# A change to a kernel

A Trainium2 kernel in Tile. Each change is traced through the code before it is run; then its result is given, and at the end why.

## The inputs

From the reference program:

~~~python
D_MODEL = 1024
BATCH = 1
SEQ = 256
DEPTH = 2
N_A_LAYERS = DEPTH // 2
N_B_LAYERS = DEPTH - N_A_LAYERS
N_DENSE = (DEPTH + 1) // 2
N_MOE = DEPTH // 2
CONV_K = 31
N_HEADS = 16
HEAD_DIM = D_MODEL // N_HEADS
MOBA_BLOCK = 256
MOBA_TOPK = 3
Q_CHUNK = 32
D_FF = ((8 * D_MODEL // 3 + 255) // 256) * 256
N_EXPERTS = 8
TOP_K_EXPERTS = 2
D_FF_EXPERT = 7 * D_MODEL // 2
ALPHA = (2.0 * DEPTH) ** 0.25
BETA = (8.0 * DEPTH) ** -0.25
LN_EPS = 1e-5
NEG_INF = -1e30
ADA_INIT = 0.5
kernel_name = "yoco_conformer_moba_deepnorm_moe"
_drawn_inputs = setup_inputs
def setup_inputs(seed: int = 0) -> dict:
    key = jax.random.key(seed)
    ks = jax.random.split(key, 32)
    D = D_MODEL
    def nrm(k, shape, std):
        return jax.random.normal(k, shape, dtype=jnp.float32) * std
    return {
        "x": nrm(ks[0], (BATCH, SEQ, D), 1.0),
        "c": nrm(ks[1], (BATCH, D), 1.0),
        "ada_w": nrm(ks[2], (DEPTH, D, 6 * D), ADA_INIT * D ** -0.5),
        "ada_b": nrm(ks[3], (DEPTH, 6 * D), 0.01),
        "ln_g": 1.0 + nrm(ks[4], (DEPTH, 2, D), 0.05),
        "ln_b": nrm(ks[5], (DEPTH, 2, D), 0.01),
        "conv_in_w": nrm(ks[6], (N_A_LAYERS, D, 2 * D), D ** -0.5),
        "conv_in_b": nrm(ks[7], (N_A_LAYERS, 2 * D), 0.01),
        "conv_dw_w": nrm(ks[8], (N_A_LAYERS, CONV_K, D), CONV_K ** -0.5),
        "conv_dw_b": nrm(ks[9], (N_A_LAYERS, D), 0.01),
        "conv_norm_g": 1.0 + nrm(ks[10], (N_A_LAYERS, D), 0.05),
        "conv_norm_b": nrm(ks[11], (N_A_LAYERS, D), 0.01),
        "conv_out_w": nrm(ks[12], (N_A_LAYERS, D, D), BETA * D ** -0.5),
        "conv_out_b": nrm(ks[13], (N_A_LAYERS, D), 0.01),
        "kv_ada_w": nrm(ks[14], (D, 2 * D), ADA_INIT * D ** -0.5),
        "kv_ada_b": nrm(ks[15], (2 * D,), 0.01),
        "w_kv": nrm(ks[16], (D, 2 * D), D ** -0.5),
        "w_q": nrm(ks[17], (N_B_LAYERS, D, D), D ** -0.5),
        "w_o": nrm(ks[18], (N_B_LAYERS, D, D), BETA * D ** -0.5),
        "ffn_w13": nrm(ks[19], (N_DENSE, D, 2 * D_FF), D ** -0.5),
        "ffn_w2": nrm(ks[20], (N_DENSE, D_FF, D), BETA * D_FF ** -0.5),
        "router_w": nrm(ks[21], (N_MOE, D, N_EXPERTS), D ** -0.5),
        "router_b": nrm(ks[22], (N_MOE, N_EXPERTS), 0.01),
        "moe_w13": nrm(ks[23], (N_MOE, N_EXPERTS, D, 2 * D_FF_EXPERT), D ** -0.5),
        "moe_w2": nrm(ks[24], (N_MOE, N_EXPERTS, D_FF_EXPERT, D), BETA * D_FF_EXPERT ** -0.5),
    }
def setup_inputs(seed=0):
    import zlib
    import numpy as np
    out = dict(_drawn_inputs(seed))
    spreads = {}
    factors = {'ada_b': 3.382,
     'conv_in_b': 5.185,
     'conv_dw_b': 4.795,
     'conv_norm_g': 2.732,
     'conv_norm_b': 20.804,
     'conv_out_b': 3.24,
     'kv_ada_b': 5.922,
     'router_b': 3.058}
    for name, (base, spread) in spreads.items():
        noise = np.random.default_rng([zlib.crc32(name.encode()), seed]).standard_normal(out[name].shape)
        drawn = base * np.exp(spread * noise) if base else spread * noise
        out[name] = jnp.asarray(drawn.astype(out[name].dtype))
    for name, factor in factors.items():
        out[name] = (out[name] * factor).astype(out[name].dtype)
    return out
~~~

## The kernel

This version passes the check below. Parts that the changes do not touch are left out, as marked.

~~~python
import math
from contextlib import ExitStack
import numpy as np
import concourse.bass as bass
import concourse.tile as tile
from concourse import mybir
from concourse.masks import make_identity
from concourse._compat import with_exitstack
F32 = mybir.dt.float32
F32R = mybir.dt.float32r
I32 = mybir.dt.int32
U32 = mybir.dt.uint32
AF = mybir.ActivationFunctionType
ALU = mybir.AluOpType
AX = mybir.AxisListType
P = 128
D = 1024
KB = D // P
S = 256
NT = S // P
CK = 31
H = 16
DH = 64
FF = 2816
NE = 8
FE = 3584
CAP = 128
ALPHA = (2.0 * 2) ** 0.25
EPS = 1e-5
SLOPES = [2.0 ** (-8.0 * (h + 1) / H) for h in range(H)]
MASKED = 2.56e32
_INS = ["x", "c", "ada_w", "ada_b", "ln_g", "ln_b", "conv_in_w", "conv_in_b", "conv_dw_w", "conv_dw_b",
        "conv_norm_g", "conv_norm_b", "conv_out_w", "conv_out_b", "kv_ada_w", "kv_ada_b", "w_kv", "w_q",
        "w_o", "ffn_w13", "ffn_w2", "router_w", "router_b", "moe_w13", "moe_w2"]
CONV_VECTOR = (((0, 0, CK), (2, 0, CK)), ((4, 0, CK), (5, 16, CK)))
CONV_POOL = ((1, 0, CK), (3, 0, CK), (5, 0, 16))
CONV_TENSOR = (6, 7)
@with_exitstack
def build(ctx: ExitStack, tc: tile.TileContext, a: dict, dbg: dict | None = None):
    nc = tc.nc
    cpool = ctx.enter_context(tc.tile_pool(name="cpool", bufs=1))
    wraw = ctx.enter_context(tc.tile_pool(name="wraw", bufs=6))
    wsp = ctx.enter_context(tc.tile_pool(name="wsp", bufs=3))
    act = ctx.enter_context(tc.tile_pool(name="act", bufs=1))
    tmp = ctx.enter_context(tc.tile_pool(name="tmp", bufs=2))
    small = ctx.enter_context(tc.tile_pool(name="small", bufs=2))
    psum = ctx.enter_context(tc.tile_pool(name="psum", bufs=4, space=bass.MemoryType.PSUM))
    def dump(name, ap):
        if dbg is not None and name in dbg:
            nc.sync.dma_start(dbg[name], ap)
    def after(*ins):
        stack = ExitStack()
        for i in ins:
            stack.enter_context(tc.issue_after(i.ins))
        return stack
    def mmps(name):
        return psum.tile([P, 512], F32, tag="mm", name=name, bufs=3)
    def accps(name):
        return psum.tile([P, 512], F32, tag="acc", name=name)
    def sideps(name):
        return psum.tile([P, 512], F32, tag="side", name=name, bufs=1)
    crows = small.tile([KB, P], F32, tag="crows", name="crows", bufs=1)
    nc.sync.dma_start(crows[:], a["c"][0].rearrange("(k p) -> k p", p=P))
    ident = cpool.tile([P, P], F32, name="ident")
    make_identity(nc, ident)
    ones = cpool.tile([P, P], F32, name="ones")
    nc.gpsimd.memset(ones[:], 1.0)
    ps = mmps("ps_c")
    nc.tensor.transpose(ps[:, :KB], crows[:], ident[:KB, :KB])
    cact = cpool.tile([P, KB], F32, name="cact")
    nc.scalar.activation(cact[:], ps[:, :KB], AF.Sigmoid)
    nc.vector.tensor_tensor(cact[:], cact[:], ps[:, :KB], op=ALU.mult)
    crep = cpool.tile([P, KB, 32], F32, name="crep")
    nc.vector.tensor_copy(crep[:], cact[:, :, None].to_broadcast([P, KB, 32]))
    C_IN_B, C_DW_B, C_NG, C_NB, C_LNG, C_LNB = 0, 16, 24, 32, 40, 72
    xtm = act.tile([P, NT, D], F32, tag="xtm", name="xtm")
    def columns():
        nc.sync.dma_start(xtm[:], a["x"][0].rearrange("(t p) d -> p t d", p=P))
        rows = tmp.tile([104, P], F32, tag="h32", name="rows")
# ... lines 80 to 86 left out
        dwrows = tmp.tile([124, 2, P], F32, tag="g32", name="dwrows")
        nc.sync.dma_start(dwrows[:], a["conv_dw_w"][0].rearrange("j (k p) -> (j k) p", p=P)
                            .rearrange("(u r) p -> r u p", u=2))
        cols = cpool.tile([P, 104], F32, name="cols")
        ps = mmps("ps_cols")
        nc.tensor.transpose(ps[:, :104], rows[:], ident[:104, :104])
        nc.vector.tensor_copy(cols[:], ps[:, :104])
        dwT = cpool.tile([P, CK * KB], F32, name="dwT")
        ps = mmps("ps_dw")
        for u in range(2):
            nc.tensor.transpose(ps[:, u * 124:(u + 1) * 124], dwrows[:, u, :], ident[:124, :124])
        nc.vector.tensor_copy(dwT[:], ps[:, :248])
        xT = act.tile([P, KB, S], F32, tag="big0", name="xT")
        for q in range(KB // 2):
            ps = mmps(f"x_tr{q}")
            for j in range(2):
                for t in range(NT):
                    k = 2 * q + j
                    nc.tensor.transpose(ps[:, j * S + t * P:j * S + (t + 1) * P], xtm[:, t, k * P:(k + 1) * P], ident[:])
            nc.scalar.activation(xT[:, 2 * q:2 * q + 2, :].rearrange("p k s -> p (k s)"), ps[:], AF.Copy)
        return cols, dwT, xT
    spare = {"e2_0_256": ("cd", 4), "eu0_1024_0": ("cd", 4), "eu0_1024_1": ("xtm", 1)}
    def load(src, shape, name):
        if name in spare:
            tag, bufs = spare.pop(name)
            t = act.tile([P] + list(shape), F32, tag=tag, name=name, bufs=bufs)
        else:
            t = wraw.tile([P] + list(shape), F32, tag="raw", name=name)
        nc.sync.dma_start(t[:], src)
        return t
    last_split, last_mm, last_norm = [], [], []
    def split(raw, shape, name, spare=False):
        if spare:
            hi, lo = [act.tile([P] + list(shape), F32R, tag="cd", name=f"{name}_{u}", bufs=4) for u in "hl"]
        else:
            hi = wsp.tile([P] + list(shape), F32R, tag="whi", name=name + "_h")
            lo = wsp.tile([P] + list(shape), F32R, tag="wlo", name=name + "_l")
        ia = nc.scalar.activation(hi[:], raw[:], AF.Copy)
        iv = nc.vector.tensor_tensor(lo[:], raw[:], hi[:].bitcast(F32), op=ALU.subtract)
        last_split[:] = [ia, iv]
        return hi, lo
    def wtile(src, shape, name, spare=False):
        return split(load(src, shape, name), shape, name, spare)
    def mm3(out, l, r, start, stop):
        (lh, ll), (rh, rl) = l, r
        nc.tensor.matmul(out, lh, rh, start=start, stop=False)
        nc.tensor.matmul(out, ll, rh, start=False, stop=False)
        return nc.tensor.matmul(out, lh, rl, start=False, stop=stop)
    class Ada:
        def __init__(self, w, b, name):
            self.w, self.b, self.name, self.k, self.raw = w, b, name, [0, 0], {}
            self.ps = sideps(name + "_ps")
        def fetch(self, h, n=KB // 2):
            for q in range(self.k[h], min(KB // 2, self.k[h] + n)):
                if (h, q) not in self.raw:
                    self.raw[h, q] = load(self.w[q * 2 * P:(q + 1) * 2 * P, h * D:(h + 1) * D]
                                          .rearrange("(j p) n -> p j n", p=P), [2, D], f"{self.name}_w{h}{q}")
        def step(self, h, n=KB // 2):
            self.fetch(h, n)
            for q in range(self.k[h], min(KB // 2, self.k[h] + n)):
                raw = self.raw.pop((h, q))
                for j in range(2):
                    for g in range(4):
                        nc.tensor.matmul(self.ps[32 * g:32 * g + 32, h * 256:(h + 1) * 256], crep[:, 2 * q + j, :],
                                         raw[:, j, g * 256:(g + 1) * 256], start=(q == 0 and j == 0),
                                         stop=(q == KB // 2 - 1 and j == 1))
            self.k[h] = min(KB // 2, self.k[h] + n)
        def done(self, h):
            self.step(h)
            bias = tmp.tile([P, 256], F32, tag="adab", name=f"{self.name}_b{h}", bufs=2)
            nc.sync.dma_start(bias[:], self.b[h * D:(h + 1) * D].rearrange("(g n) -> g n", g=4)[:, None, :]
                              .to_broadcast([4, 32, 256]))
            e = small.tile([P, 256], F32, tag="adae", name=f"{self.name}_e{h}", bufs=2)
            nc.vector.tensor_tensor(e[:], self.ps[:, h * 256:(h + 1) * 256], bias[:], op=ALU.add)
            return e
    def ada_cols(e, name):
        c = small.tile([P, KB], F32, tag="adac", name=name + "_c", bufs=9)
        ps = mmps(name + "_tr")
        for m in range(2):
            nc.tensor.transpose(ps[:, m * P:(m + 1) * P], e[:, m * P:(m + 1) * P], ident[:])
        nc.vector.tensor_copy(c[:].rearrange("p (g m) -> p g m", g=4),
                              ps[:, :2 * P].rearrange("p (m g r) -> p g m r", m=2, g=4)[:, :, :, 0])
        return c
    def row_parts(e, name):
        for g in range(4):
            ps = mmps(f"{name}_ps{g}")
            gs = slice(32 * g, 32 * g + 1)
            nc.tensor.matmul(ps[:, :256], ones[gs, :], e[gs, :], start=True, stop=True)
            yield slice(g * 256, (g + 1) * 256), ps[:, :256]
    def gate_row(e, name):
        r = act.tile([P, D], F32, tag="grow", name=name, bufs=1)
        for sl, ps in row_parts(e, name):
            nc.scalar.activation(r[:, sl], ps, AF.Copy, bias=1.0)
        return r
    def row_bcast(src, name, tag="row", bufs=2):
        r = act.tile([P, D], F32, tag=tag, name=name, bufs=bufs)
        nc.sync.dma_start(r[:], src[None, :].to_broadcast([P, D]))
        return r
    def affine(sc, sh, ln, name):
        A = small.tile([P, KB], F32, tag="affA", name=name + "_A", bufs=4)
        B = small.tile([P, KB], F32, tag="affB", name=name + "_B", bufs=4)
        if ln is None:
            nc.vector.tensor_scalar(A[:], sc, 1.0, None, op0=ALU.add)
            nc.vector.tensor_copy(B[:], sh)
        else:
            g = cols[:, C_LNG + 8 * ln:C_LNG + 8 * ln + 8]
            b = cols[:, C_LNB + 8 * ln:C_LNB + 8 * ln + 8]
            nc.vector.scalar_tensor_tensor(A[:], sc, 1.0, g, op0=ALU.add, op1=ALU.mult)
            nc.vector.scalar_tensor_tensor(B[:], sc, 1.0, b, op0=ALU.add, op1=ALU.mult)
            nc.vector.tensor_tensor(B[:], B[:], sh, op=ALU.add)
        return A, B
    def pair8(name, tag, shape=(KB, S)):
        n = {"ab": 2, "cd": 4}[tag]
        return [act.tile([P] + list(shape), F32R, tag=tag, name=f"{name}_{u}", bufs=n) for u in "hl"]
    def to_dmajor(src, name):
        pss = [accps(f"{name}_tr{q}") for q in range(KB // 2)]
        for t in range(NT):
            for q in range(KB // 2):
                for j in range(2):
                    k = 2 * q + j
                    tr = nc.tensor.transpose(pss[q][:, j * S + t * P:j * S + (t + 1) * P],
                                             src[:, t, k * P:(k + 1) * P], ident[:])
        last_mm[:] = [tr]
        return pss
    def modulate(pss, aff, name, tag):
        (A, B), (hh, hl) = aff, pair8(name, tag)
        for q, ps in enumerate(pss):
            h32 = tmp.tile([P, 2, S], F32, tag="h32", name=f"{name}_f{q}")
            ks = slice(2 * q, 2 * q + 2)
            for j in range(2):
                k = 2 * q + j
                la = nc.scalar.activation(h32[:, j, :], ps[:, j * S:(j + 1) * S], AF.Identity,
                                          scale=A[:, k:k + 1], bias=B[:, k:k + 1])
            nc.vector.tensor_copy(hh[:, ks, :], h32[:])
            lv = nc.vector.tensor_tensor(hl[:, ks, :], h32[:], hh[:, ks, :].bitcast(F32), op=ALU.subtract)
        return (hh, hl), (la, lv)
    def rstd_of(var, name, n=1):
        w = small.tile([P, 3, n], F32, tag=f"lnw{n}", name=name + "_w")
        v, t, r = w[:, 0], w[:, 1], w[:, 2]
        nc.vector.tensor_scalar(v, var, EPS, None, op0=ALU.add)
        nc.vector.tensor_scalar(t.bitcast(I32), v.bitcast(I32), 1, None, op0=ALU.arith_shift_right)
        nc.vector.tensor_scalar(r.bitcast(I32), t.bitcast(I32), -1, 0x5F3759DF, op0=ALU.mult, op1=ALU.add)
        nc.vector.tensor_scalar(v, v, -0.5, None, op0=ALU.mult)
        for _ in range(3):
            if n == 1:
                nc.vector.scalar_tensor_tensor(t, r, v, r, op0=ALU.mult, op1=ALU.mult)
            else:
                nc.vector.tensor_tensor(t, r, r, op=ALU.mult)
                nc.vector.tensor_tensor(t, t, v, op=ALU.mult)
            nc.vector.scalar_tensor_tensor(r, t, 1.5, r, op0=ALU.add, op1=ALU.mult)
        return r
    def post_ln(acc, G, XB, name):
        xhat = XB if acc is None else act.tile([P, NT, D], F32, tag="big0", name=name)
        for t in range(NT):
            st = small.tile([P, 2, 6], F32, tag="bnst", name=f"{name}_st{t}")
            for n in range(2):
                sl = slice(n * 512, (n + 1) * 512)
                if acc is not None:
                    nc.vector.tensor_tensor(xhat[:, t, sl], acc[t][n][:], G[:, sl], op=ALU.mult)
                    nc.vector.tensor_tensor(xhat[:, t, sl], xhat[:, t, sl], XB[:, t, sl], op=ALU.add)
                nc.vector.bn_stats(st[:, n, :], xhat[:, t, sl])
            mv = small.tile([P, 2], F32, tag="bnmv", name=f"{name}_mv{t}")
            nc.vector.bn_aggr(mv[:], st[:])
            r = rstd_of(mv[:, 1:2], f"{name}_{t}")
            last_norm[:] = [nc.vector.tensor_scalar(xhat[:, t, :], xhat[:, t, :], mv[:, 0:1], r, op0=ALU.subtract,
                                                    op1=ALU.mult)]
        return xhat
    def ln_rows(ln):
        l, i = divmod(ln, 2)
        return row_bcast(a["ln_g"][l, i], f"lng{ln}"), row_bcast(a["ln_b"][l, i], f"lnb{ln}")
    def next_xb(xhat, rows, name):
        xb = act.tile([P, NT, D], F32, tag="xtm", name=name)
        g, b = rows
        for t in range(NT):
            for n in range(2):
                ns = slice(n * 512, (n + 1) * 512)
                nc.vector.scalar_tensor_tensor(xb[:, t, ns], xhat[:, t, ns], ALPHA, g[:, ns], op0=ALU.mult,
                                               op1=ALU.mult)
        for t in range(NT):
            for n in range(2):
                ns = slice(n * 512, (n + 1) * 512)
                nc.vector.scalar_tensor_tensor(xb[:, t, ns], b[:, ns], ALPHA, xb[:, t, ns], op0=ALU.mult, op1=ALU.add)
        return xb
    def rows_tm(acc, tiles, nrows):
        for t in range(NT):
            ts = slice(t * P, (t + 1) * P)
            for n in range(2):
                cs = slice(n * 512, (n + 1) * 512)
                for r0, (gh, gl, b0), (wh, wl) in tiles:
                    for j in range(2):
                        last_mm[:] = [mm3(acc[t][n][:], (gh[:, b0 + j, ts], gl[:, b0 + j, ts]), (wh[:, j, cs], wl[:, j, cs]),
                            r0 + j * P == 0, r0 + j * P == nrows - P)]
    def row_tile(w, r0, name, spare=False):
        return wtile(w[r0:r0 + 2 * P, :].rearrange("(k p) n -> p k n", p=P), [2, D], f"{name}{r0}", spare)
    def proj_tm(hT, w, name, behind=()):
        acc = [[accps(f"{name}_a{t}{n}") for n in range(2)] for t in range(NT)]
        tiles = [(q * 2 * P, (hT[0], hT[1], 2 * q), w[q] if isinstance(w, list) else row_tile(w, q * 2 * P, name))
                 for q in range(KB // 2)]
        for i, part in enumerate((tiles[:1], tiles[1:2], tiles[2:])):
            with after(*behind[i:i + 1]):
                rows_tm(acc, part, D)
        return acc
    def coltile(w, c0, width, q, name):
        n = 2048 // width
        return wtile(w[q * n * P:(q + 1) * n * P, c0:c0 + width].rearrange("(k p) n -> p k n", p=P), [n, width],
                     f"{name}_{q}")
    def colchunk(w, c0, width, name, lead=()):
        return list(lead) + [coltile(w, c0, width, q, name) for q in range(len(lead), KB * width // 2048)]
    def dmajor(ps, tiles, hT):
        k0 = 0
        for wh, wl in tiles:
            n = wh.shape[1]
            for f in range(2 * len(ps)):
                out = ps[f // 2][:, f % 2 * S:(f % 2 + 1) * S]
                fs = slice(f * P, (f + 1) * P)
                for k in range(n):
                    mm3(out, (wh[:, k, fs], wl[:, k, fs]), (hT[0][:, k0 + k, :], hT[1][:, k0 + k, :]),
                        k0 + k == 0 and f % 2 == 0, k0 + k == KB - 1 and f % 2 == 1)
            k0 += n
    aw, ab = a["ada_w"], a["ada_b"]
    def ada_group(l, g, name):
        return Ada(aw[l, :, g * 2048:(g + 1) * 2048], ab[l, g * 2048:(g + 1) * 2048], name)
# ... lines 309 to 313 left out
    def tap_w(i, j):
        return dwT[:, j * KB + i:j * KB + i + 1]
    def conv_diag(i, u):
        dgs[i, u] = act.tile([P, 16, P], F32, tag="cd", name=f"dg{i}_{u}", bufs=4)
        for j in range(16 * u, min(CK, 16 * u + 16)):
            nc.scalar.activation(dgs[i, u][:, j % 16, :], ident[:], AF.Copy, scale=tap_w(i, j))
# ... lines 320 to 323 left out
    A, B = affine(c00c[:], c00h[:], None, "aff0")
    hT = pair8("h0", "ab")
    for q in range(KB // 2):
        ks = slice(2 * q, 2 * q + 2)
# ... lines 328 to 331 left out
    U = act.tile([P, KB, S + CK - 1], F32, tag="big0", name="U")
    nc.gpsimd.memset(U[:, :, 0:CK - 1], 0.0)
    dw = act.tile([P, KB, S], F32, tag="cd", name="dw", bufs=4)
    win = a["conv_in_w"][0]
    def conv_vector(grp):
        dst, ps = {}, [accps(f"cvv{i}") for i, _, _ in grp]
        for u, (i, j0, j1) in enumerate(grp):
            dst[i] = dw[:, i, :] if j0 == 0 else tmp.tile([P, S], F32, tag="g32", name=f"cp{i}")[:]
# ... lines 340 to 350 left out
    def conv_pool(i, j0, j1):
        nc.scalar.activation(dw[:, i, :], U[:, i, j0:j0 + S], AF.Identity, scale=tap_w(i, j0),
                             bias=cols[:, C_DW_B + i:C_DW_B + i + 1])
        for b0 in range(j0 + 1, j1, 4):
            pr = tmp.tile([P, 4, S], F32, tag="gm", name=f"pr{i}_{b0}")
            for j in range(b0, min(j1, b0 + 4)):
                nc.scalar.activation(pr[:, j - b0, :], U[:, i, j:j + S], AF.Copy, scale=tap_w(i, j))
                nc.gpsimd.tensor_tensor(dw[:, i, :], dw[:, i, :], pr[:, j - b0, :], op=ALU.add)
    def conv_tensor(i):
        ps = mmps(f"cv{i}")
        for j in range(CK):
            nc.tensor.matmul(ps[:, :S], dgs[i, j // 16][:, j % 16, :], U[:, i, j:j + S], start=(j == 0),
                             stop=(j == CK - 1))
        nc.scalar.activation(dw[:, i, :], ps[:, :S], AF.Identity, bias=cols[:, C_DW_B + i:C_DW_B + i + 1])
    for ch in range(4):
        wg = colchunk(win, D + ch * 256, 256, f"cig{ch}")
        ps = mmps(f"cgp{ch}")
        sg = tmp.tile([P, 2, S], F32, tag="h32", name=f"sg{ch}")
# ... lines 369 to 374 left out
        ps = mmps(f"cap{ch}")
        dmajor([ps], wa, hT)
        for j in range(2):
            i = ch * 2 + j
            nc.vector.scalar_tensor_tensor(U[:, i, CK - 1:], ps[:, j * S:(j + 1) * S],
                                           cols[:, C_IN_B + i:C_IN_B + i + 1], sg[:, j, :],
                                           op0=ALU.add, op1=ALU.mult)
    for i, j0, j1 in CONV_POOL:
        conv_pool(i, j0, j1)
    parts = {}
    for grp in CONV_VECTOR:
        parts.update(conv_vector(grp))
    bout = row_bcast(a["conv_out_b"][0], "bout")
    e01 = ada_group(0, 1, "e01")
    e01.step(0)
    conv_tensor(CONV_TENSOR[0])
    conv_diag(CONV_TENSOR[1], 1)
    conv_tensor(CONV_TENSOR[1])
    G01 = gate_row(e01.done(0), "G01")
    c01h = ada_cols(e01.done(1), "c01h")
    for i, j0, j1 in (p for grp in CONV_VECTOR for p in grp):
        if j0:
            nc.vector.tensor_tensor(dw[:, i, :], dw[:, i, :], parts[i], op=ALU.add)
    nc.vector.tensor_tensor(bout[:], bout[:], G01[:], op=ALU.mult)
    nc.vector.scalar_tensor_tensor(xtm[:], xtm[:], ALPHA, bout[:, None, :].to_broadcast([P, NT, D]),
                                   op0=ALU.mult, op1=ALU.add)
    lnr = ln_rows(0)
    dump("U", U[:, :, CK - 1:])
    dump("dw", dw[:])
    wout = [row_tile(a["conv_out_w"][0], q * 2 * P, "cout", q == 3) for q in range(KB // 2)]
    bst = small.tile([P, NT, KB // 2, 6], F32, tag="cnst", name="cn_st", bufs=1)
    for i, k0 in enumerate((0, 2, 4, 6)):
        ps = mmps(f"cn_tr{k0}")
        for t in range(NT):
            for j in range(2):
                nc.tensor.transpose(ps[:, t * S + j * P:t * S + (j + 1) * P], dw[:, k0 + j, t * P:(t + 1) * P], ident[:])
        for t in range(NT):
            nc.vector.bn_stats(bst[:, t, i, :], ps[:, t * S:(t + 1) * S])
    mv = small.tile([P, NT, 2], F32, tag="cnmv", name="cn_mv", bufs=1)
    for t in range(NT):
        nc.vector.bn_aggr(mv[:, t, :], bst[:, t])
    rn = small.tile([P, 2, NT], F32, tag="cnrn", name="cn_rn", bufs=1)
    rc = rstd_of(mv[:, :, 1], "cn", n=NT)
    dgm = tmp.tile([P, 2 * NT, P], F32, tag="g32", name="cn_dg")
    for t in range(NT):
        nc.vector.tensor_scalar(dgm[:, t, :], ident[:], rc[:, t:t + 1], None, op0=ALU.mult)
    nc.vector.scalar_tensor_tensor(rn[:, 0, :], mv[:, :, 0], -1.0, rc, op0=ALU.mult, op1=ALU.mult)
    for t in range(NT):
        nc.vector.tensor_scalar(dgm[:, NT + t, :], ident[:], rn[:, 0, t:t + 1], None, op0=ALU.mult)
    e02 = ada_group(0, 2, "e02")
    c02c = ada_cols(e02.done(0), "c02c")
    psr = accps("cn_rows")
    for u in range(2):
        rows = nc.tensor.matmul(psr[:, u * S:(u + 1) * S], ones[:],
                                dgm[:, u * NT:(u + 1) * NT, :].rearrange("p t c -> p (t c)"), start=True, stop=True)
    zh, zl = pair8("z", "ab")
    for q in range(KB // 2):
        ks = slice(2 * q, 2 * q + 2)
        for u, op in enumerate((ALU.mult, ALU.add)):
            nc.vector.tensor_tensor(dw[:, ks, :], dw[:, ks, :],
                                    psr[:, None, u * S:(u + 1) * S].to_broadcast([P, 2, S]), op=op)
        z32 = tmp.tile([P, 2, S], F32, tag="h32", name=f"z{q}")
        for j in range(2):
            k = 2 * q + j
            nc.scalar.activation(z32[:, j, :], dw[:, k, :], AF.Silu, scale=cols[:, C_NG + k:C_NG + k + 1],
                                 bias=cols[:, C_NB + k:C_NB + k + 1])
        nc.scalar.activation(zh[:, ks, :], z32[:], AF.Copy)
        nc.vector.tensor_tensor(zl[:, ks, :], z32[:], zh[:, ks, :].bitcast(F32), op=ALU.subtract)
    acc = proj_tm((zh, zl), wout, "cout")
    w13, w2 = a["ffn_w13"][0], a["ffn_w2"][0]
    lead = [coltile(w13, 0, 512, 0, "fa0")]
    with after(*last_mm):
        G02e = e02.done(1)
    xh0 = post_ln(acc, G01, xtm, "xh0")
    dump("xh0", xh0[:])
    hT, last = modulate(to_dmajor(xh0, "x1"), affine(c02c[:], c01h[:], 0, "aff1"), "h1", "ab")
    G02 = gate_row(G02e, "G02")
    ekv = Ada(a["kv_ada_w"], a["kv_ada_b"], "ekv")
    acc = [[accps(f"ff_a{t}{n}") for n in range(2)] for t in range(NT)]
    def ffn_up(c0, width, lead=()):
        nb = width // P
        gt = act.tile([P, 2, nb, S], F32R, tag="cd", name=f"gt{c0}", bufs=4)
        gh, gl = gt[:, 0], gt[:, 1]
        ss = []
        wa = colchunk(w13, c0, width, f"fa{c0}", lead)
        pss = [mmps(f"fap{c0}_{q}") for q in range(nb // 2)]
        dmajor(pss, wa, hT)
        for q, ps in enumerate(pss):
            ss.append(tmp.tile([P, 512], F32, tag="h32", name=f"s{c0}_{q}"))
            nc.scalar.activation(ss[q][:], ps[:], AF.Silu)
        wb = colchunk(w13, FF + c0, width, f"fb{c0}")
        pss = [mmps(f"fbp{c0}_{q}") for q in range(nb // 2)]
        dmajor(pss, wb, hT)
        for q, ps in enumerate(pss):
            g = tmp.tile([P, 512], F32, tag="g32", name=f"g{c0}_{q}")
            nc.vector.tensor_tensor(g[:], ss[q][:], ps[:], op=ALU.mult)
            ghq = gh[:, 2 * q:2 * q + 2, :].rearrange("p k s -> p (k s)")
            nc.scalar.activation(ghq, g[:], AF.Copy)
            nc.vector.tensor_tensor(gl[:, 2 * q:2 * q + 2, :].rearrange("p k s -> p (k s)"), g[:],
                                    ghq.bitcast(F32), op=ALU.subtract)
        return [(c0 + 2 * q * P, (gh, gl, 2 * q)) for q in range(nb // 2)]
    def ffn_down(parts):
        rows_tm(acc, [(r0, b0, row_tile(w2, r0, "f2_")) for r0, b0 in parts], FF)
    pend = []
    for i, c0 in enumerate(range(0, FF, 512)):
        if i == 0:
            with after(*last):
                nxt = ffn_up(c0, 512, lead)
            with after(last_split[1]):
                xb = next_xb(xh0, lnr, "xb1")
            lnr = ln_rows(1)
        else:
            nxt = ffn_up(c0, min(512, FF - c0))
        if i < 2:
            ekv.step(i)
        if i == 2:
            ckvh, ckvc = [ada_cols(ekv.done(h), f"ckv{h}") for h in range(2)]
            e10 = ada_group(1, 0, "e10")
        if i in (3, 4):
            e10.step(i - 3)
        if i == 4:
            c10h, c10c = [ada_cols(e10.done(h), f"c10{h}") for h in range(2)]
            e11 = ada_group(1, 1, "e11")
        while len(pend) > 1:
            ffn_down([pend.pop(0)])
        pend += nxt
    while len(pend) > 2:
        ffn_down([pend.pop(0)])
    ffn_down(pend)
    wkv, wq, wo = a["w_kv"], a["w_q"][0], a["w_o"][0]
    lead = [coltile(wq, 0, 512, 0, "qk0q")]
    e11.fetch(0)
    e11.fetch(1)
    with after(*last_mm):
        e11.step(0)
# ... lines 510 to 512 left out
    pss = to_dmajor(xh1, "x2")
    with after(*last_mm):
        e11.step(1)
    hq, last = modulate(pss, aq, "hq", "cd")
    with after(*last):
        lead.append(coltile(wq, 0, 512, 1, "qk0q"))
    hkv, last = modulate(pss, akv, "hkv", "ab")
    qT = act.tile([P, KB, S], F32, tag="big0", name="qT")
    kT = act.tile([P, KB, S], F32, tag="cd", name="kT", bufs=4)
    V = act.tile([P, NT, D], F32, tag="cd", name="V", bufs=4)
# ... lines 523 to 538 left out
    SP = [(0, P), (P, P + S)]
    dist = act.tile([P, P + S], F32, tag="dist", name="dist")
# ... lines 541 to 546 left out
    def scores(hb, bank):
        sc = act.tile([P, 2, P + S], F32, tag="cd", name=f"sc{hb}", bufs=4)
        mx = small.tile([P, NT, 2], F32, tag="mx", name=f"mx{hb}")
        sm = small.tile([P, NT, 2], F32, tag="sm", name=f"sm{hb}")
# ... lines 551 to 577 left out
    for hb in range(KB):
        sc = scs.pop(hb)
        pso = mmps(f"pso{hb}")
        PT = tmp.tile([P, 2, S + P], F32, tag="gm", name=f"PT{hb}")
# ... lines 582 to 599 left out
    sel = cpool.tile([P, NE], F32, name="sel")
# ... lines 601 to 603 left out
    rw = act.tile([P, KB, 32], F32, tag="dist", name="rw")
    nc.gpsimd.memset(rw[:], 0.0)
    nc.sync.dma_start(rw[:, :, :NE], a["router_w"][0].rearrange("(k p) e -> p k e", p=P))
    rb = act.tile([P, NE], F32, tag="rb", name="rb")
    nc.sync.dma_start(rb[:], a["router_b"][0][None, :].to_broadcast([P, NE]))
    ioe = small.tile([P, CAP], F32, tag="ioe", name="ioe", bufs=1)
    nc.gpsimd.iota(ioe[:], pattern=[[1, CAP]], base=0, channel_multiplier=0, allow_small_or_imprecise_dtypes=True)
    tri = cpool.tile([P, P], F32, name="tri")
# ... lines 612 to 617 left out
    pss = to_dmajor(xh2, "x3")
    A, B = affine(c12c[:], c11h[:], 2, "aff3")
    psl = mmps("logits")
    for q, ps in enumerate(pss):
        h32 = tmp.tile([P, 2, S], F32, tag="h32", name=f"r_f{q}")
# ... lines 623 to 632 left out
    lgT = tmp.tile([P, S], F32, tag="g32", name="lgT")
# ... lines 634 to 642 left out
    lg = small.tile([P, NT, NE], F32, tag="lg", name="lg", bufs=1)
# ... lines 644 to 646 left out
    top = small.tile([P, NT, 8], F32, tag="top", name="top", bufs=1)
    tix = small.tile([P, NT, 8], U32, tag="tix", name="tix", bufs=1)
# ... lines 649 to 651 left out
    tif = small.tile([P, NT, 2], F32, tag="tif", name="tif", bufs=1)
    nc.vector.tensor_copy(tif[:], tix[:, :, 0:2])
    pick = small.tile([P, NT, 2, NE], F32, tag="pick", name="pick", bufs=1)
    nc.vector.tensor_tensor(pick[:], ioe[:, None, None, :NE].to_broadcast([P, NT, 2, NE]),
                            tif[:, :, :, None].to_broadcast([P, NT, 2, NE]), op=ALU.is_equal)
    M = small.tile([P, NT, NE], F32, tag="M", name="M", bufs=1)
# ... lines 658 to 662 left out
    m1 = small.tile([P, NT, NE], F32, tag="m1", name="m1", bufs=1)
    nc.vector.tensor_scalar(m1[:], M[:], -4096.0, 4096.0, op0=ALU.mult, op1=ALU.add)
    pos = small.tile([P, NT, NE], F32, tag="pos", name="pos", bufs=1)
    last_pos = nc.vector.tensor_tensor(pos[:], m1[:], psp[:, 0:2 * NE].rearrange("p (t e) -> p t e", t=NT), op=ALU.add)
    pos2 = small.tile([P, NT, NE], F32, tag="pos2", name="pos2", bufs=1)
    gates = small.tile([P, NT, NE], F32, tag="gates", name="gates", bufs=1)
    cmi = small.tile([P, 1], I32, tag="cmi", name="cmi", bufs=1)
    w01 = small.tile([P, 2, NT], F32, tag="w01", name="w01", bufs=1)
    nc.vector.tensor_tensor(w01[:, 1, :], top[:, :, 1], top[:, :, 0], op=ALU.subtract)
    nc.scalar.activation(w01[:, 1, :], w01[:, 1, :], AF.Exp)
    def route_rest():
# ... lines 674 to 684 left out
        cmax = small.tile([P, 1], F32, tag="cmax", name="cmax", bufs=1)
        nc.vector.tensor_reduce(cmax[:], psn[:, 0:NE], axis=AX.X, op=ALU.max)
        nc.vector.tensor_copy(cmi[:], cmax[:])
    class Gather:
        def __init__(self, e0, n, posx, name):
            self.n, self.name = n, name
            self.oneh = tmp.tile([P, NT, n, CAP], F32R, tag="oneh", name=name + "_P", bufs=1)
            for t in range(NT):
                for i in range(n):
                    self.last = nc.vector.tensor_scalar(self.oneh[:, t, i, :], ioe[:], posx[:, t, e0 + i:e0 + i + 1],
                                                        None, op0=ALU.is_equal)
            self.xe = [act.tile([P, 2, KB, CAP], F32R, tag="cd", name=f"{name}_x{i}", bufs=4) for i in range(n)]
            self.pt = [act.tile([P, S], F32R, tag="pt", name=f"{name}_pt{i}", bufs=4) for i in range(n)]
        def block(self, k, bank=mmps):
# ... lines 699 to 705 left out
            x32 = tmp.tile([P, n, CAP], F32, tag="h32", name=f"{self.name}_f{k}")
# ... lines 707 to 713 left out
        def transposes(self):
            for i in range(self.n):
                ps = sideps(f"{self.name}_pt{i}")
                for t in range(NT):
                    nc.tensor.transpose(ps[:, t * P:(t + 1) * P], self.oneh[:, t, i, :].bitcast(F32), ident[:])
                nc.scalar.activation(self.pt[i][:], ps[:, :S], AF.Copy)
        def result(self):
            return [(x[:, 0], x[:, 1], p) for x, p in zip(self.xe, self.pt)]
    def exp_up(e, j, xe, lead=()):
        w = a["moe_w13"][0, e]
        ps = []
        for c0 in (j * 512, FE + j * 512):
            wt = colchunk(w, c0, 512, f"eu{e}_{c0}", lead)
            lead = ()
            ps.append(mmps(f"eup{e}_{c0}"))
            for k in range(KB):
                wh, wl = wt[k // 4]
                last_mm[:] = [mm3(ps[-1][:], (xe[0][:, k, :], xe[1][:, k, :]), (wh[:, k % 4, :], wl[:, k % 4, :]), k == 0,
                                   k == KB - 1)]
        pa, pb = ps
        s = tmp.tile([P, 512], F32, tag="h32", name=f"es{e}_{j}")
        g = tmp.tile([P, 512], F32, tag="g32", name=f"eg{e}_{j}")
        nc.scalar.activation(s[:], pa[:], AF.Silu)
        nc.vector.tensor_tensor(g[:], s[:], pb[:], op=ALU.mult)
        pt = sideps(f"ept{e}_{j}")
        for m in range(4):
            nc.tensor.transpose(pt[:, m * P:(m + 1) * P], g[:, m * P:(m + 1) * P], ident[:])
        gt = tmp.tile([P, 2, 4, CAP], F32R, tag="gm", name=f"egt{e}_{j}")
        gh, gl = gt[:, 0], gt[:, 1]
        ghf = gh.rearrange("p m c -> p (m c)")
        nc.scalar.activation(ghf, pt[:], AF.Copy)
        nc.vector.tensor_tensor(gl.rearrange("p m c -> p (m c)"), pt[:], ghf.bitcast(F32), op=ALU.subtract)
        return e, j, gh, gl
    oacc = {}
    def exp_down(e, j, gh, gl):
        if j == 0:
            oacc[e] = [accps(f"eo{e}_{n}") for n in range(2)]
        o = oacc[e]
        w = a["moe_w2"][0, e]
        for q in range(2):
            r0 = j * 512 + q * 256
            wh, wl = wtile(w[r0:r0 + 256, :].rearrange("(k p) n -> p k n", p=P), [2, D], f"e2_{e}_{r0}")
            for jj in range(2):
                m = 2 * q + jj
                for n in range(2):
                    ns = slice(n * 512, (n + 1) * 512)
                    mm3(o[n][:], (gh[:, m, :], gl[:, m, :]), (wh[:, jj, ns], wl[:, jj, ns]),
                        j == 0 and m == 0, j == FE // 512 - 1 and m == 3)
    def weigh(e):
        o = oacc.pop(e)
        om = act.tile([P, 2, 2, 512], F32R, tag="big0", name=f"om{e}")
        for n in range(2):
            ns = slice(n * 512, (n + 1) * 512)
            og = tmp.tile([P, 512], F32, tag="g32", name=f"og{e}_{n}")
            nc.vector.tensor_tensor(og[:], o[n][:], G12[:, ns], op=ALU.mult)
            nc.scalar.activation(om[:, n, 0, :], og[:], AF.Copy)
            nc.vector.tensor_tensor(om[:, n, 1, :], og[:], om[:, n, 0, :].bitcast(F32), op=ALU.subtract)
        return om
    def combine(e, om, pt, n):
        ns = slice(n * 512, (n + 1) * 512)
        for t in range(NT):
            ps = mmps(f"cb{e}_{n}{t}")
            nc.tensor.matmul(ps[:], pt[:, t * P:(t + 1) * P], om[:, n, 0, :], start=True, stop=False)
            nc.tensor.matmul(ps[:], pt[:, t * P:(t + 1) * P], om[:, n, 1, :], start=False, stop=True)
            nc.vector.scalar_tensor_tensor(xb[:, t, ns], ps[:], gates[:, t, e:e + 1], xb[:, t, ns],
                                           op0=ALU.mult, op1=ALU.add)
    def experts(posx, name, lead=None, first=None, fin=None):
        gat = Gather(0, 2, posx, f"{name}0")
        hot = gat.last
        for k in range(KB):
            gat.block(k, accps)
        xes = gat.result()
        pend = None
        for e in range(NE):
            for j in range(FE // 512):
                if first is not None and e == 0 and 1 <= j < 4:
                    first[j - 1]()
                if e == j == 0 and first is not None:
                    with after(hot):
                        lead.append(coltile(a["moe_w13"][0, 0], 0, 512, 1, "eu0_0"))
                    with after(gat.last):
                        nxt = exp_up(e, j, xes[e], lead)
                    with after(gat.last, *last_mm):
                        gat.transposes()
                else:
                    nxt = exp_up(e, j, xes[e])
                    if e == j == 0:
                        gat.transposes()
                if e > 0 and j in (2, 3):
                    combine(e - 1, om, xes[e - 1][2], j - 2)
                if pend is not None:
                    exp_down(*pend)
                if e > 0 and j == 0:
                    om = weigh(e - 1)
                pend = nxt
                if e % 2 and e < NE - 1:
                    if j == 1:
                        gat = Gather(e + 1, 2, posx, f"{name}{e + 1}")
                    elif 2 <= j < 6:
                        gat.block(2 * j - 4)
                        gat.block(2 * j - 3)
                    elif j == 6:
                        gat.transposes()
                        xes += gat.result()
                if e == NE - 1 and j == 0 and fin is not None:
                    fin()
        exp_down(*pend)
        om = weigh(NE - 1)
        for n in range(2):
            combine(NE - 1, om, xes[NE - 1][2], n)
    fin = []
    def fin_rows():
        fin.append(row_bcast(a["ln_g"][1, 1], "fin_g"))
        fin.append(row_bcast(a["ln_b"][1, 1], "fin_b"))
    G12 = None
    def gate2():
        nonlocal G12
        G12 = gate_row(e12.done(1), "G12")
    def resid():
        nonlocal xb
        xb = next_xb(xh2, lnr, "xb3")
    experts(pos, "g", lead, (route_rest, gate2, resid), fin_rows)
    nmax = nc.values_load(cmi[0:1, 0:1], min_val=0, max_val=S)
    with tc.If(nmax > CAP):
        experts(pos2, "v")
    xo = post_ln(None, None, xb, "xo")
    g, b = fin
    for t in range(NT):
        nc.vector.tensor_tensor(xo[:, t, :], xo[:, t, :], g[:], op=ALU.mult)
        nc.vector.tensor_tensor(xo[:, t, :], xo[:, t, :], b[:], op=ALU.add)
        nc.sync.dma_start(a["out"][0, t * P:(t + 1) * P, :], xo[:, t, :])
def kernel(**inputs):
    import numpy as _np
    import concourse.bacc as _bacc
    import concourse.tile as _tile
    from concourse import mybir as _mybir
    from concourse.bass_utils import run_bass_kernel_spmd as _run
    nc = _bacc.Bacc("TRN2", target_bir_lowering=False, num_devices=1)
    arrays, args = {}, {}
    for name in _INS:
        v = _np.ascontiguousarray(inputs[name])
        arrays[f"in_{name}_dram"] = v
        args[name] = nc.dram_tensor(f"in_{name}_dram", v.shape, _mybir.dt.from_np(v.dtype), kind="ExternalInput").ap()
    args["out"] = nc.dram_tensor("out_0_dram", (1, S, D), F32, kind="ExternalOutput").ap()
    with _tile.TileContext(nc, schedule_with_timeline_sim=True) as tc:
        build(tc, args)
    r = _run(nc, [arrays], core_ids=[0])
    return r.results[0]["out_0_dram"]
~~~

## The check

Each version is built for the chip and then run in the instruction-level simulator with its race detector on. The run must end, and the outputs must be finite and agree with the reference within bounds. A version can fail by a data race, a semaphore race, a deadlock, NaN or inf, wrong values, a read of memory that it has not written, or a refusal by the build. The simulator fills memory that was never written with NaN and refuses most reads of bytes that still belong to an earlier tile. Tile gives a tile its slot at its first write; tiles of one tag take their slots in the order in which the code first writes them, while other ready work may be reordered; a deadlock over slots is found when the kernel is built.

## Change 1, to the kernel above

~~~diff
--- before.py
+++ after.py
@@ -32,8 +32,8 @@
 _INS = ["x", "c", "ada_w", "ada_b", "ln_g", "ln_b", "conv_in_w", "conv_in_b", "conv_dw_w", "conv_dw_b",
         "conv_norm_g", "conv_norm_b", "conv_out_w", "conv_out_b", "kv_ada_w", "kv_ada_b", "w_kv", "w_q",
         "w_o", "ffn_w13", "ffn_w2", "router_w", "router_b", "moe_w13", "moe_w2"]
-CONV_VECTOR = (((0, 0, CK), (2, 0, CK)), ((4, 0, CK), (5, 16, CK)))
-CONV_POOL = ((1, 0, CK), (3, 0, CK), (5, 0, 16))
+CONV_VECTOR = (((0, 0, CK), (2, 0, CK)), ((4, 0, CK), (5, 18, CK)))
+CONV_POOL = ((1, 0, CK), (3, 0, CK), (5, 0, 18))
 CONV_TENSOR = (6, 7)
 @with_exitstack
 def build(ctx: ExitStack, tc: tile.TileContext, a: dict, dbg: dict | None = None):
@@ -114,7 +114,7 @@
             t = wraw.tile([P] + list(shape), F32, tag="raw", name=name)
         nc.sync.dma_start(t[:], src)
         return t
-    last_split, last_mm, last_norm = [], [], []
+    last_split, last_mm, last_norm, last_gt = [], [], [], []
     def split(raw, shape, name, spare=False):
         if spare:
             hi, lo = [act.tile([P] + list(shape), F32R, tag="cd", name=f"{name}_{u}", bufs=4) for u in "hl"]
@@ -220,21 +220,22 @@
             nc.vector.tensor_copy(hh[:, ks, :], h32[:])
             lv = nc.vector.tensor_tensor(hl[:, ks, :], h32[:], hh[:, ks, :].bitcast(F32), op=ALU.subtract)
         return (hh, hl), (la, lv)
-    def rstd_of(var, name, n=1):
+    def rstd_of(var, name, n=1, out=None):
         w = small.tile([P, 3, n], F32, tag=f"lnw{n}", name=name + "_w")
         v, t, r = w[:, 0], w[:, 1], w[:, 2]
         nc.vector.tensor_scalar(v, var, EPS, None, op0=ALU.add)
         nc.vector.tensor_scalar(t.bitcast(I32), v.bitcast(I32), 1, None, op0=ALU.arith_shift_right)
         nc.vector.tensor_scalar(r.bitcast(I32), t.bitcast(I32), -1, 0x5F3759DF, op0=ALU.mult, op1=ALU.add)
         nc.vector.tensor_scalar(v, v, -0.5, None, op0=ALU.mult)
-        for _ in range(3):
+        for i in range(3):
             if n == 1:
                 nc.vector.scalar_tensor_tensor(t, r, v, r, op0=ALU.mult, op1=ALU.mult)
             else:
                 nc.vector.tensor_tensor(t, r, r, op=ALU.mult)
                 nc.vector.tensor_tensor(t, t, v, op=ALU.mult)
-            nc.vector.scalar_tensor_tensor(r, t, 1.5, r, op0=ALU.add, op1=ALU.mult)
-        return r
+            to = r if out is None or i < 2 else out
+            nc.vector.scalar_tensor_tensor(to, t, 1.5, r, op0=ALU.add, op1=ALU.mult)
+        return to
     def post_ln(acc, G, XB, name):
         xhat = XB if acc is None else act.tile([P, NT, D], F32, tag="big0", name=name)
         for t in range(NT):
@@ -395,9 +396,6 @@
     for i, j0, j1 in (p for grp in CONV_VECTOR for p in grp):
         if j0:
             nc.vector.tensor_tensor(dw[:, i, :], dw[:, i, :], parts[i], op=ALU.add)
-    nc.vector.tensor_tensor(bout[:], bout[:], G01[:], op=ALU.mult)
-    nc.vector.scalar_tensor_tensor(xtm[:], xtm[:], ALPHA, bout[:, None, :].to_broadcast([P, NT, D]),
-                                   op0=ALU.mult, op1=ALU.add)
     lnr = ln_rows(0)
     dump("U", U[:, :, CK - 1:])
     dump("dw", dw[:])
@@ -407,7 +405,7 @@
         ps = mmps(f"cn_tr{k0}")
         for t in range(NT):
             for j in range(2):
-                nc.tensor.transpose(ps[:, t * S + j * P:t * S + (j + 1) * P], dw[:, k0 + j, t * P:(t + 1) * P], ident[:])
+                tr = nc.tensor.transpose(ps[:, t * S + j * P:t * S + (j + 1) * P], dw[:, k0 + j, t * P:(t + 1) * P], ident[:])
         for t in range(NT):
             nc.vector.bn_stats(bst[:, t, i, :], ps[:, t * S:(t + 1) * S])
     mv = small.tile([P, NT, 2], F32, tag="cnmv", name="cn_mv", bufs=1)
@@ -422,11 +420,15 @@
     for t in range(NT):
         nc.vector.tensor_scalar(dgm[:, NT + t, :], ident[:], rn[:, 0, t:t + 1], None, op0=ALU.mult)
     e02 = ada_group(0, 2, "e02")
-    c02c = ada_cols(e02.done(0), "c02c")
+    with after(tr):
+        e02.step(0)
+    e02.fetch(1)
     psr = accps("cn_rows")
     for u in range(2):
         rows = nc.tensor.matmul(psr[:, u * S:(u + 1) * S], ones[:],
                                 dgm[:, u * NT:(u + 1) * NT, :].rearrange("p t c -> p (t c)"), start=True, stop=True)
+    with after(rows):
+        e02.step(1, 1)
     zh, zl = pair8("z", "ab")
     for q in range(KB // 2):
         ks = slice(2 * q, 2 * q + 2)
@@ -439,17 +441,27 @@
             nc.scalar.activation(z32[:, j, :], dw[:, k, :], AF.Silu, scale=cols[:, C_NG + k:C_NG + k + 1],
                                  bias=cols[:, C_NB + k:C_NB + k + 1])
         nc.scalar.activation(zh[:, ks, :], z32[:], AF.Copy)
-        nc.vector.tensor_tensor(zl[:, ks, :], z32[:], zh[:, ks, :].bitcast(F32), op=ALU.subtract)
+        lz = nc.vector.tensor_tensor(zl[:, ks, :], z32[:], zh[:, ks, :].bitcast(F32), op=ALU.subtract)
+    with after(lz):
+        nc.vector.tensor_tensor(bout[:], bout[:], G01[:], op=ALU.mult)
+        for t in range(NT):
+            nc.vector.scalar_tensor_tensor(xtm[:, t, :], xtm[:, t, :], ALPHA, bout[:], op0=ALU.mult, op1=ALU.add)
     acc = proj_tm((zh, zl), wout, "cout")
     w13, w2 = a["ffn_w13"][0], a["ffn_w2"][0]
     lead = [coltile(w13, 0, 512, 0, "fa0")]
+    with after(lz):
+        c02c = ada_cols(e02.done(0), "c02c")
     with after(*last_mm):
+        e02.step(1)
         G02e = e02.done(1)
+    ekv = Ada(a["kv_ada_w"], a["kv_ada_b"], "ekv")
+    ekv.fetch(0, 3)
     xh0 = post_ln(acc, G01, xtm, "xh0")
     dump("xh0", xh0[:])
-    hT, last = modulate(to_dmajor(xh0, "x1"), affine(c02c[:], c01h[:], 0, "aff1"), "h1", "ab")
-    G02 = gate_row(G02e, "G02")
-    ekv = Ada(a["kv_ada_w"], a["kv_ada_b"], "ekv")
+    pss = to_dmajor(xh0, "x1")
+    with after(*last_mm):
+        ekv.step(0, 3)
+    hT, last = modulate(pss, affine(c02c[:], c01h[:], 0, "aff1"), "h1", "ab")
     acc = [[accps(f"ff_a{t}{n}") for n in range(2)] for t in range(NT)]
     def ffn_up(c0, width, lead=()):
         nb = width // P
@@ -478,13 +490,15 @@
     pend = []
     for i, c0 in enumerate(range(0, FF, 512)):
         if i == 0:
-            with after(*last):
+            with after(last[1]):
                 nxt = ffn_up(c0, 512, lead)
             with after(last_split[1]):
                 xb = next_xb(xh0, lnr, "xb1")
             lnr = ln_rows(1)
         else:
             nxt = ffn_up(c0, min(512, FF - c0))
+        if i == 0:
+            G02 = gate_row(G02e, "G02")
         if i < 2:
             ekv.step(i)
         if i == 2:
@@ -741,8 +755,9 @@
         gt = tmp.tile([P, 2, 4, CAP], F32R, tag="gm", name=f"egt{e}_{j}")
         gh, gl = gt[:, 0], gt[:, 1]
         ghf = gh.rearrange("p m c -> p (m c)")
-        nc.scalar.activation(ghf, pt[:], AF.Copy)
-        nc.vector.tensor_tensor(gl.rearrange("p m c -> p (m c)"), pt[:], ghf.bitcast(F32), op=ALU.subtract)
+        ia = nc.scalar.activation(ghf, pt[:], AF.Copy)
+        iv = nc.vector.tensor_tensor(gl.rearrange("p m c -> p (m c)"), pt[:], ghf.bitcast(F32), op=ALU.subtract)
+        last_gt[:] = [ia, iv]
         return e, j, gh, gl
     oacc = {}
     def exp_down(e, j, gh, gl):
@@ -750,6 +765,24 @@
             oacc[e] = [accps(f"eo{e}_{n}") for n in range(2)]
         o = oacc[e]
         w = a["moe_w2"][0, e]
+        if e == NE - 1 and j == FE // 512 - 1:
+            for n in range(2):
+                src = w[j * 512:(j + 1) * 512, n * 512:(n + 1) * 512].rearrange("(k p) n -> p k n", p=P)
+                parts = [(0, 4)] if n == 0 else [(0, 2), (2, 4)]
+                name = f"e2_{e}_last{n}"
+                raw = wraw.tile([P, 4, 512], F32, tag="raw", name=name)
+                hi = wsp.tile([P, 4, 512], F32R, tag="whi", name=name + "_h")
+                lo = wsp.tile([P, 4, 512], F32R, tag="wlo", name=name + "_l")
+                for k0, k1 in parts:
+                    nc.sync.dma_start(raw[:, k0:k1], src[:, k0:k1])
+                for k0, k1 in parts:
+                    with after(*last_gt[1 - n:]):
+                        nc.scalar.activation(hi[:, k0:k1], raw[:, k0:k1], AF.Copy)
+                        nc.vector.tensor_tensor(lo[:, k0:k1], raw[:, k0:k1], hi[:, k0:k1].bitcast(F32),
+                                                op=ALU.subtract)
+                for m in range(4):
+                    mm3(o[n][:], (gh[:, m, :], gl[:, m, :]), (hi[:, m, :], lo[:, m, :]), False, m == 3)
+            return
         for q in range(2):
             r0 = j * 512 + q * 256
             wh, wl = wtile(w[r0:r0 + 256, :].rearrange("(k p) n -> p k n", p=P), [2, D], f"e2_{e}_{r0}")
@@ -775,8 +808,10 @@
             ps = mmps(f"cb{e}_{n}{t}")
             nc.tensor.matmul(ps[:], pt[:, t * P:(t + 1) * P], om[:, n, 0, :], start=True, stop=False)
             nc.tensor.matmul(ps[:], pt[:, t * P:(t + 1) * P], om[:, n, 1, :], start=False, stop=True)
-            nc.vector.scalar_tensor_tensor(xb[:, t, ns], ps[:], gates[:, t, e:e + 1], xb[:, t, ns],
-                                           op0=ALU.mult, op1=ALU.add)
+            onto(e, ps, t, ns)
+    def onto(e, ps, t, ns):
+        nc.vector.scalar_tensor_tensor(xb[:, t, ns], ps[:], gates[:, t, e:e + 1], xb[:, t, ns], op0=ALU.mult,
+                                       op1=ALU.add)
     def experts(posx, name, lead=None, first=None, fin=None):
         gat = Gather(0, 2, posx, f"{name}0")
         hot = gat.last
@@ -818,9 +853,15 @@
                 if e == NE - 1 and j == 0 and fin is not None:
                     fin()
         exp_down(*pend)
-        om = weigh(NE - 1)
+        o, pt = oacc.pop(NE - 1), xes[NE - 1][2]
         for n in range(2):
-            combine(NE - 1, om, xes[NE - 1][2], n)
+            ns = slice(n * 512, (n + 1) * 512)
+            og = tmp.tile([P, 512], F32, tag="g32", name=f"og{NE - 1}_{n}")
+            nc.vector.tensor_tensor(og[:], o[n][:], G12[:, ns], op=ALU.mult)
+            for t in range(NT):
+                ps = mmps(f"cb{NE - 1}_{n}{t}")
+                nc.tensor.matmul(ps[:], pt[:, t * P:(t + 1) * P].bitcast(F32), og[:], start=True, stop=True)
+                onto(NE - 1, ps, t, ns)
     fin = []
     def fin_rows():
         fin.append(row_bcast(a["ln_g"][1, 1], "fin_g"))
@@ -833,15 +874,33 @@
         nonlocal xb
         xb = next_xb(xh2, lnr, "xb3")
     experts(pos, "g", lead, (route_rest, gate2, resid), fin_rows)
+    g, b = fin
+    mvf = small.tile([P, NT, 2], F32, tag="mvf", name="mvf", bufs=1)
+    rf = small.tile([P, NT], F32, tag="rf", name="rf", bufs=1)
+    xo = act.tile([P, NT, D], F32, tag="big0", name="xo")
+    def final_norm(name):
+        for t in range(NT):
+            st = small.tile([P, 2, 6], F32, tag="bnst", name=f"{name}_st{t}")
+            for n in range(2):
+                nc.vector.bn_stats(st[:, n, :], xb[:, t, n * 512:(n + 1) * 512])
+            nc.vector.bn_aggr(mvf[:, t, :], st[:])
+        rstd_of(mvf[:, :, 1], name, NT, rf[:])
+        for t in range(NT):
+            for n in range(2):
+                ns = slice(n * 512, (n + 1) * 512)
+                nc.vector.scalar_tensor_tensor(xo[:, t, ns], xb[:, t, ns], mvf[:, t, 0:1], g[:, ns], op0=ALU.subtract,
+                                               op1=ALU.mult)
+    final_norm("xo")
     nmax = nc.values_load(cmi[0:1, 0:1], min_val=0, max_val=S)
     with tc.If(nmax > CAP):
         experts(pos2, "v")
-    xo = post_ln(None, None, xb, "xo")
-    g, b = fin
+        final_norm("xov")
     for t in range(NT):
-        nc.vector.tensor_tensor(xo[:, t, :], xo[:, t, :], g[:], op=ALU.mult)
-        nc.vector.tensor_tensor(xo[:, t, :], xo[:, t, :], b[:], op=ALU.add)
-        nc.sync.dma_start(a["out"][0, t * P:(t + 1) * P, :], xo[:, t, :])
+        for n in range(2):
+            ns = slice(n * 512, (n + 1) * 512)
+            nc.vector.scalar_tensor_tensor(xo[:, t, ns], xo[:, t, ns], rf[:, t:t + 1], b[:, ns], op0=ALU.mult,
+                                           op1=ALU.add)
+            nc.sync.dma_start(a["out"][0, t * P:(t + 1) * P, ns], xo[:, t, ns])
 def kernel(**inputs):
     import numpy as _np
     import concourse.bacc as _bacc
~~~

### Trace

1. The hunks, in order.
- `CONV_VECTOR`/`CONV_POOL`: block 5 splits at tap 18, not 16.
- `last_gt` list added.
- `rstd_of` gains `out`, written on the last Newton trip.
- The `bout`/`xtm` fold moves after z, per t, behind `lz`.
- `tr` is named. `e02` goes in pieces (side bank, `raw` slots), with `c02c` later.
- `ekv` is made earlier, fetches 3, and steps after the x1 transposes.
- `G02` moves behind the first `ffn_up`, which waits on `last[1]` only.
- `exp_down` for e=7, j=6 loads by column halves (tags `raw`, `whi`, `wlo`).
- `combine` uses `onto`.
- The last expert combines from fp32 `og` (tag `g32`), with no `weigh`.
- The tail has new tiles `mvf`, `rf` and `xo` (act, tag `big0`), and `final_norm` runs before and inside the `If`. The output goes in four DMAs.

2. Taps: do the parts cover block 5 once? Pool takes tap 0 by activation, then b0 = 1, 5, 9, 13, 17, the last with `min(18, 21)`, so taps 1..17. The vector part is `(5, 18, CK)`, 13 taps, and `if j0` adds `parts[5]`. The body of `conv_vector` is partly left out, so whether it handles an odd count is not shown. Its printed line picks a `g32` tile for any nonzero j0, which fits 18 as well as 16.

3. `rstd_of` with `out=rf[:]`, n=2: i=0 and i=1 write r, and i=2 gives `to = out`, reading t and r. With `out=None`, `to` is r on all three trips, so older callers get the same value. `rf` is [P, 2], matching t.

4. The fold of `bout`: `row` has 2 slots. `bout` and `lng0` take them, and `lnb0` waits for `bout`, whose last read is now after `lz`. Does `lz` depend on `lnb0`? `lz` needs `zh`, `dw`, `psr` and `dgm`, none of them from `lnr`, whose first reader is `next_xb`. A later ready load need not stay behind `lnb0`. `post_ln` reads `xtm` afterwards. No cycle.

5. The `e02` pieces. `step(0)` advances k[0] to 4, and `step(1, 1)` does q=0 of half 1 with `start=True`. The Trainium skill's PSUM page says such a start clears bits over the bank and quadrants, not data. Half 0 is already complete, so nothing is lost. `step(1)` then does q=1..3 without start. `e02.done(0)` finds k[0]=4 and only reads columns 0..255; Tile orders that read against the matmuls of the same bank.

Raw slots: after `step(1, 1)` three `e02` tiles are held, then `lead` and three `ekv` tiles want slots, 7 against 6. Three e02 tiles free after `proj_tm`, which needs none of the newcomers. `lead` needs a `whi` slot, freed when the `wout` matmuls finish. The wait resolves.

6. `ekv` in the side bank: its first write is `ekv.step(0, 3)`, coded after `e02.done(1)` has been traced. The side slot frees when both e02 reads finish. The later `ekv.step(0)` does only q=3, with `start` false and `stop` true. Order and flags hold.

7. `G02`: `grow` has one slot, held by G01 until `post_ln` ends. `G02` is written after the first `ffn_up`; its input `G02e` is one of two `adae` slots, and the next `done` is at i=2. It closes there.

8. The last `exp_down`: for n=0 `last_gt[1:]` is [iv], for n=1 `last_gt[0:]` is both. `pend` for e=7, j=6 was produced by the most recent `exp_up`, so the entries are current. `raw` is [P, 4, 512], 8 KiB as before; both part lists cover k 0..3. Four m trips with start False and stop at m=3 match rows j*512 to j*512+511. Correct.

9. The last expert: `pt` bitcast to F32 and `og` F32 make a plain fp32 matmul of 512 columns, one bank. `og` holds the gated output that `om` split in two, so the value is the same. `G12` is set by `gate2`. Fine.

10. `final_norm` arithmetic: (xb − mean)·g, then times `rf` plus b. That equals ((xb − mean)·rstd)·g + b. `rf`, `mvf` and `fin` are written before use. `g` and `b` stay live across the `If`; inside it `fin` and `first` are None, so no `row` tile is wanted there.

11. Who else uses tag `big0` while `xo` lives? `act` is opened with `bufs=1` and `xo = act.tile([P, NT, D], F32, tag="big0", name="xo")` gives no `bufs`, so there is one slot. The history: the xT, U, xh0, qT family, later `xh2` read by `resid`, then om0..om6 of the first `experts` call. `om6` is last read in `combine(6, ...)` at e=7, so `xo` may take the slot at its first write in `final_norm("xo")`.

`xo` is then read after the `If`, by `nc.vector.scalar_tensor_tensor(xo[:, t, ns], xo[:, t, ns], rf[:, t:t + 1], b[:, ns], ...)` and by the four output DMAs. Its release depends on all of its accessors, so it comes after them.

12. Between those points the code traces `experts(pos2, "v")` under `tc.If(nmax > CAP)`. There, at e=1, j=0, `om = weigh(e - 1)` runs `om = act.tile([P, 2, 2, 512], F32R, tag="big0", name=f"om{e}")`. Only expert 7 lost its `weigh`; experts 0 to 6 still call it, seven `big0` tiles inside the branch. Could any be written before `xo` takes the slot? No: tiles of one tag are first written in code order, and `xo` comes first. So `om0` of the branch waits for the release of `xo`.

13. Can `xo` be released first? That needs `final_norm("xov")` inside the branch, and the final multiply and DMAs after it. `final_norm("xov")` reads `xb`, which the branch's `combine(0, om, ...)` writes, and `combine` reads `om0`. Also, an `If` is scheduled as a unit, so the code after it that depends on the block, as the final multiply does on `final_norm("xov")`, cannot move ahead of the `om0` write. The chain is closed: `om0` waits for the slot, the slot for the last readers of `xo`, and these for `om0`.

Does it depend on the data? No: the branch is traced and scheduled whether or not `nmax` exceeds 128.

14. Was this cycle in the earlier version? There `post_ln(None, None, xb, "xo")` set `xhat = XB`, so xo was the `xtm` tile and no `big0` tile was live across the branch. The new tile makes it.

15. Weighing. Steps 2 to 10 show no other fault in the printed lines; the left-out part of `conv_vector` is the one open place. The slot cycle of steps 11 to 13 is certain on every schedule and is met when the kernel is built, before any value is computed. The forecast is a deadlock over the single `big0` slot.

Verdict before the run: it deadlocks (chance of passing: 4 in 100).

### Result

The version deadlocked.

~~~text
DeadlockException: Deadlock detected!
Tile v4_P_15592 (needed by I-15593, InstTensorScalarPtr from kernel.py::708) is waiting for a slot of tag 'oneh' of pool 'tmp' (bufs=1); all of that tag's slots are held by v2_P_13725.
Tile om0_13592 (needed by I-13595, InstActivation from kernel.py::802) is waiting for a slot of tag 'big0' of pool 'act' (bufs=1); all of that tag's slots are held by xo_12503.
Tile eg1_1_13676 (needed by I-13678, InstTensorTensor from kernel.py::751) is waiting for a slot of tag 'g32' of pool 'tmp' (bufs=2); all of that tag's slots are held by og0_0_13593, og0_1_13597.
Tile eu1_1536_1_h_13894 (needed by I-13896, InstActivation from kernel.py::124) is waiting for a slot of tag 'whi' of pool 'wsp' (bufs=3); all of that tag's slots are held by e2_1_512_h_13830, e2_1_768_h_13848, eu1_1536_0_h_13888.
Tile eu1_2048_1_14044 (needed by I-14045, InstDMACopy from kernel.py::115) is waiting for a slot of tag 'raw' of pool 'wraw' (bufs=6); all of that tag's slots are held by e2_1_1024_13980, e2_1_1280_13998, eu1_1536_1_13892, eu1_2048_0_14038, eu1_5120_0_13923, eu1_5120_1_13929.
If the tiles on a line above must be live at the same time, raise bufs= for their tag or give some of them another tag.
  line 917, in kernel: with _tile.TileContext(nc, schedule_with_timeline_sim=True) as tc:
~~~

## Trying a fix

Steps 11 to 13 found this fault. The message's `om0_13592`, at line 802 in `weigh`, waits for `big0` of pool `act` (bufs=1), held by `xo_12503`; the `oneh`, `g32`, `whi` and `raw` lines queue behind it. A repair must keep `xo` from living across the `If`.

~~~diff
--- before.py
+++ after.py
@@ -878,5 +878,4 @@
     mvf = small.tile([P, NT, 2], F32, tag="mvf", name="mvf", bufs=1)
     rf = small.tile([P, NT], F32, tag="rf", name="rf", bufs=1)
-    xo = act.tile([P, NT, D], F32, tag="big0", name="xo")
     def final_norm(name):
         for t in range(NT):
@@ -886,9 +885,4 @@
             nc.vector.bn_aggr(mvf[:, t, :], st[:])
         rstd_of(mvf[:, :, 1], name, NT, rf[:])
-        for t in range(NT):
-            for n in range(2):
-                ns = slice(n * 512, (n + 1) * 512)
-                nc.vector.scalar_tensor_tensor(xo[:, t, ns], xb[:, t, ns], mvf[:, t, 0:1], g[:, ns], op0=ALU.subtract,
-                                               op1=ALU.mult)
     final_norm("xo")
     nmax = nc.values_load(cmi[0:1, 0:1], min_val=0, max_val=S)
@@ -899,7 +893,9 @@
         for n in range(2):
             ns = slice(n * 512, (n + 1) * 512)
-            nc.vector.scalar_tensor_tensor(xo[:, t, ns], xo[:, t, ns], rf[:, t:t + 1], b[:, ns], op0=ALU.mult,
+            nc.vector.scalar_tensor_tensor(xb[:, t, ns], xb[:, t, ns], mvf[:, t, 0:1], g[:, ns], op0=ALU.subtract,
+                                           op1=ALU.mult)
+            nc.vector.scalar_tensor_tensor(xb[:, t, ns], xb[:, t, ns], rf[:, t:t + 1], b[:, ns], op0=ALU.mult,
                                            op1=ALU.add)
-            nc.sync.dma_start(a["out"][0, t * P:(t + 1) * P, ns], xo[:, t, ns])
+            nc.sync.dma_start(a["out"][0, t * P:(t + 1) * P, ns], xb[:, t, ns])
 def kernel(**inputs):
     import numpy as _np
~~~

The statistics and `rf` still come before the `If`, but the row product is now made in place in `xb` after it. No `big0` tile spans the branch, so `om0` can follow `om6`. The branch still reads an unnormalised `xb`, and no 8 KiB tile is added. The arithmetic is unchanged. The remaining risk is a fault in the branch or in the new last `exp_down` that the deadlock hid. Chance of passing: 86 in 100.

The patched version passed the check.

The run confirms that the cycle is gone, and the check found no second fault behind it. The text shown does not tell whether `nmax` exceeded `CAP` in that run, so it does not show that the body of the `If` was executed; the patched version was not run on a chip. The sentence that a repair must keep `xo` from living across the `If` was too strict: the message also names more `bufs` or another tag, which would need room for one more tile of at least 8 KiB and was not tried. The patch cures the fault: no `big0` tile lives across the branch. It gives up the separate `xo` tile and the subtraction and product with `g` before the `If`. Statistics, `rf` and the four output DMAs stay. No other printed tile needs the same mending.

## Why change 1 failed

The rule is Tile's: a tile is released only after all its accessors, so the only slot of a tag cannot serve both a tile written before a conditional block and still used after it by code that depends on the block, and another tile first written inside the block. The single slot and its holder come from the message and the code. Before the change `post_ln(None, None, xb, "xo")` worked in place in the `xtm` tile, which kept `big0` free across the branch.

On a chip. The build stops while the instructions are being ordered, so no program exists and nothing reaches a chip.

The trace in hindsight. The forecast was right, by the right cause: steps 11 to 13 hold and decide the case. Step 14 correctly tells why the earlier version escaped.

Step 2 rested on the left-out body of `conv_vector`. The deadlock message did not settle it; the patched version keeps the split at 18 and passed, which bears the step's reading out.

To carry over. When a tile with a shared tag is kept live across a conditional block, list every tile of that tag first written inside the block, including those in functions it calls again. With a single slot such a tile deadlocks where the later use of the kept tile depends on the block, as here.
